# A change to a kernel

A Trainium2 kernel in Tile. Each change is traced through the code before it is run; then its result is given, and at the end why.

## The inputs

From the reference program:

~~~python
D_MODEL = 2048
BATCH = 1
SEQ = 256
DEPTH = 2
GRID_W = 64
N_MIXERS = 2
HEAD_DIM = 128
A_HEADS = 16
A_KV_HEADS = 4
ROPE_THETA = 10000.0
A_Q_BLOCK = 128
A_QKV_WIDTH = (A_HEADS + 2 * A_KV_HEADS) * HEAD_DIM
B_GROUPS = ((128, 1), (512, 4), (2048, 16))
B_HEADS_PER_GROUP = 8
B_Q_BLOCK = 64
B_WIDTH = len(B_GROUPS) * B_HEADS_PER_GROUP * HEAD_DIM
B_QKV_WIDTH = 3 * B_WIDTH
REL_BUCKETS = 32
REL_MAX_DISTANCE = 1024
D_FF = 5632
CONV_WIDTH = 3
EPS = 1e-6
NEG_INF = -1e30
N_A_LAYERS = (DEPTH + 1) // 2
N_B_LAYERS = DEPTH // 2
kernel_name = "hybrid_axial_gqa_dilated_convffn_encoder"
_drawn_inputs = setup_inputs
def setup_inputs(seed: int = 0) -> dict:
    key = jax.random.key(seed)
    ks = jax.random.split(key, 16)
    f32 = jnp.float32
    nrm = lambda k, shape, sc: jax.random.normal(k, shape, f32) * sc
    return {
        "x": jax.random.normal(ks[0], (BATCH, SEQ, D_MODEL), f32),
        "a_w_qkv": nrm(ks[1], (N_A_LAYERS, D_MODEL, A_QKV_WIDTH), D_MODEL ** -0.5),
        "a_w_o": nrm(ks[2], (N_A_LAYERS, A_HEADS * HEAD_DIM, D_MODEL), (A_HEADS * HEAD_DIM) ** -0.5),
        "a_q_gain": 1.0 + nrm(ks[3], (N_A_LAYERS, HEAD_DIM), 0.02),
        "a_k_gain": 1.0 + nrm(ks[4], (N_A_LAYERS, HEAD_DIM), 0.02),
        "b_w_qkv": nrm(ks[5], (N_B_LAYERS, D_MODEL, B_QKV_WIDTH), D_MODEL ** -0.5),
        "b_w_o": nrm(ks[6], (N_B_LAYERS, B_WIDTH, D_MODEL), B_WIDTH ** -0.5),
        "rel_bias": nrm(ks[7], (REL_BUCKETS, len(B_GROUPS) * B_HEADS_PER_GROUP), 0.5),
        "mix_norm": 1.0 + nrm(ks[8], (DEPTH, D_MODEL), 0.02),
        "ffn_norm": 1.0 + nrm(ks[9], (DEPTH, D_MODEL), 0.02),
        "w_up": nrm(ks[10], (DEPTH, D_MODEL, 2 * D_FF), D_MODEL ** -0.5),
        "conv_w": nrm(ks[11], (DEPTH, CONV_WIDTH, 2 * D_FF), CONV_WIDTH ** -0.5),
        "conv_b": nrm(ks[12], (DEPTH, 2 * D_FF), 0.01),
        "w_down": nrm(ks[13], (DEPTH, D_FF, D_MODEL), D_FF ** -0.5),
        "final_norm": 1.0 + nrm(ks[14], (D_MODEL,), 0.02),
    }
def setup_inputs(seed=0):
    import zlib
    import numpy as np
    out = dict(_drawn_inputs(seed))
    spreads = {}
    factors = {'a_q_gain': 8.0,
     'a_k_gain': 8.0,
     'mix_norm': 8.0,
     'conv_b': 5.507,
     'final_norm': 21.625,
     'ffn_norm': 4.929,
     'rel_bias': 3.565}
    for name, (base, spread) in spreads.items():
        noise = np.random.default_rng([zlib.crc32(name.encode()), seed]).standard_normal(out[name].shape)
        drawn = base * np.exp(spread * noise) if base else spread * noise
        out[name] = __import__('jax').numpy.asarray(drawn.astype(out[name].dtype))
    for name, factor in factors.items():
        out[name] = (out[name] * factor).astype(out[name].dtype)
    return out
~~~

## The kernel

This version passes the check below. Parts that the changes do not touch are left out, as marked.

~~~python
from contextlib import ExitStack
import concourse.bass as bass
import concourse.tile as tile
from concourse import mybir
from concourse._compat import with_exitstack
F32 = mybir.dt.float32
F32R = mybir.dt.float32r
AF = mybir.ActivationFunctionType
ALU = mybir.AluOpType
AX = mybir.AxisListType
P = 128
D = 2048
NT = 256
# ... lines 14 to 16 left out
NROW = 32 * NPAIR
HALVES = ((0, 6), (6, 11))
SCALE = 128.0 ** -0.5
NRAW, NHL = 4, 4
# ... lines 21 to 25 left out
def tile_encoder(ctx: ExitStack, tc: tile.TileContext, x, xT, w_a, w_ao, q_gain, k_gain, w_b, w_bo,
                 rel_bias, gains, w_up, conv, w_down, final_norm, rope, ident_c, onehot, out):
    nc = tc.nc
    PS = bass.MemoryType.PSUM
    cpool = ctx.enter_context(tc.tile_pool(name="cpool", bufs=1))
    hpool = ctx.enter_context(tc.tile_pool(name="hpool", bufs=1))
    spool = ctx.enter_context(tc.tile_pool(name="spool", bufs=1))
    small = ctx.enter_context(tc.tile_pool(name="small", bufs=2))
    accp = ctx.enter_context(tc.tile_pool(name="accp", bufs=4, space=PS))
    psp = ctx.enter_context(tc.tile_pool(name="psp", bufs=4, space=PS))
    dpool = ctx.enter_context(tc.tile_pool(name="dpool", bufs=1, space=bass.MemoryType.DRAM))
    ident = cpool.tile([P, P], F32, name="ident")
# ... lines 38 to 42 left out
    nc.gpsimd.memset(ones, 1.0)
    nc.scalar.dma_start(gain, gains)
    nc.scalar.activation(act0, nhalf, AF.Copy)
    nc.gpsimd.dma_start(ident, ident_c)
    h = hpool.tile([P, 2, D], F32, name="h")
    uid = [0]
    def nm(s):
        uid[0] += 1
        return f"{s}_{uid[0]}"
    def ps_tile():
        return psp.tile([P, 512], F32, tag="ps", name=nm("ps"))
    turn = [0]
    def copy(o, i):
        turn[0] ^= 1
        if turn[0]:
# ... lines 58 to 85 stand in the diff
            if pieces < 4 or i % 2 == 0:
                raws.append(spool.tile([P, 2, 512], F32, tag="raw", name=nm("raw"), bufs=NRAW))
            w = min(w, 1024)
            r = raws[-1].rearrange("p a c -> p (a c)")
            k = i % 2 if pieces == 4 else 0
            nc.sync.dma_start(r[:, k * w:(k + 1) * w], wap[:, i * w:(i + 1) * w])
            if mid is not None:
                mid(i)
        def mms(order):
            for m, kt in order:
                (wh, wl), j = hls[kt // 2], kt % 2
                xh, xl = lhs[4 * kg + kt][:2]
                st, sp = first and kt == 0, last and kt == 3
                c = slice(m * P, (m + 1) * P)
                nc.tensor.matmul(accs[m], xh[:, c], wh[:, j, :], start=st, stop=False)
# ... lines 101 to 103 left out
        for s in range(2):
            wh = spool.tile([P, 2, 512], F32R, tag="wh", name=nm("wh"), bufs=NHL)
            wl = spool.tile([P, 2, 512], F32R, tag="wl", name=nm("wl"), bufs=NHL)
            r = raws[s]
            with tc.high_priority(offset=AHEAD):
                for i in range(max(pieces // 2, 1)):
                    c = slice(i, i + 1) if pieces == 4 else slice(0, 2)
                    nc.scalar.activation(wh[:, c], r[:, c], AF.Copy)
                    nc.vector.tensor_tensor(wl[:, c], r[:, c], wh[:, c].bitcast(F32), ALU.subtract)
            hls.append((wh, wl))
            if not by_m:
                for kt in (2 * s, 2 * s + 1):
                    mms([(m, kt) for m in range(2)])
                    step(kt % 2 == 0)
        if by_m:
            mms([(m, kt) for m in range(2) for kt in range(4)])
    def new_acc():
        return [accp.tile([P, 512], F32, tag="acc", name=nm("acc")) for _ in range(2)]
    def project(w, n, lhs, kgs, by_m=False):
        accs = new_acc()
        for i, kg in enumerate(kgs):
            end = i == len(kgs) - 1
            feed(accs, lhs, kg, w[n, kg], i == 0, end, by_m and end)
        return accs
    def project_last(w, n, lhs, kgs, first_done, last_done):
        accs = new_acc()
        for i, kg in enumerate(kgs[:-2]):
            feed(accs, lhs, kg, w[n, kg], i == 0, False)
        tail = []
        for kg in kgs[-2:]:
            hls = []
            for i in range(2):
                raw, wh, wl = (spool.tile([P, 2, 512], dt, tag=t, name=nm(t), bufs=b)
                               for t, dt, b in (("raw", F32, NRAW), ("wh", F32R, NHL), ("wl", F32R, NHL)))
                nc.sync.dma_start(raw.rearrange("p a c -> p (a c)"), w[n, kg][:, i * 1024:(i + 1) * 1024])
                with tc.high_priority(offset=AHEAD):
                    nc.scalar.activation(wh, raw, AF.Copy)
                    nc.vector.tensor_tensor(wl, raw, wh.bitcast(F32), ALU.subtract)
                hls.append((wh, wl))
            tail.append((kg, hls))
        def mms(o, m, cols, kg, hls, first, last):
            for kt in range(4):
                (wh, wl), j = hls[kt // 2], kt % 2
                xh, xl = lhs[4 * kg + kt][:2]
                c = slice(m * P, (m + 1) * P)
                nc.tensor.matmul(o, xh[:, c], wh[:, j, cols], start=first and kt == 0, stop=False)
                nc.tensor.matmul(o, xh[:, c], wl[:, j, cols], start=False, stop=False)
                nc.tensor.matmul(o, xl[:, c], wh[:, j, cols], start=False, stop=last and kt == 3)
        for i, (kg, hls) in enumerate(tail):
            mms(accs[0], 0, slice(0, 512), kg, hls, False, i == 1)
        first_done(accs[0])
        mms(accs[1], 1, slice(0, 512), *tail[0], False, True)
        parts = []
        for a in range(2):
            o = ps_tile()[:, :NT]
# ... lines 159 to 169 stand in the diff
                    kg = kgs[i]
# ... lines 171 to 177 stand in the diff
        if lo is None:
            copy(hi, src)
            return
        nc.scalar.activation(hi, src, AF.Copy)
        nc.vector.tensor_tensor(lo, src, hi.bitcast(F32), ALU.subtract)
    def split_scaled(hi, lo, src, sc):
        nc.scalar.activation(hi, src, AF.Copy, scale=sc)
        if lo is None:
            return
        nc.vector.scalar_tensor_tensor(lo, src, sc, hi.bitcast(F32), ALU.mult, ALU.subtract)
    def mm3(o, lhsT, rhs, ls, rs, start, stop):
        (lh, ll), (rh, rl) = lhsT, rhs
        if ll is None:
            nc.tensor.matmul(o, lh[ls], rh[rs], start=start, stop=stop)
            return
        nc.tensor.matmul(o, lh[ls], rh[rs], start=start, stop=False)
        nc.tensor.matmul(o, lh[ls], rl[rs], start=False, stop=False)
        nc.tensor.matmul(o, ll[ls], rh[rs], start=False, stop=stop)
    def pair_tile(pool, shape, tag, bufs=1, whole=False):
        if whole:
            return pool.tile(shape, F32, tag=tag + "h", name=nm(tag), bufs=bufs), None
        return tuple(pool.tile(shape, F32R, tag=tag + c, name=nm(tag + c), bufs=bufs) for c in "hl")
    def new_hT(kt):
        t = hpool.tile([P, 2 * NT], F32R, tag=f"x{kt}", name=nm("xh"))
        return t[:, :NT], t[:, NT:], t
    def new_slot(kt):
        return (hpool.tile([P, NT], F32R, tag=f"ah{kt}", name=nm("ah")),
                hpool.tile([P, NT], F32R, tag=f"al{kt}", name=nm("al")))
    def new_slots(kts):
        return {kt: new_slot(kt) for kt in kts}
    def sumsq_cols(ss, n, junk):
        for m in range(2):
            nc.scalar.activation(junk(), h[:, m, n * 512:(n + 1) * 512], AF.Square,
                                 accum_out=ss[:, m, n:n + 1])
    def quad_tile(pool, tag, bufs=1):
        return pool.tile([P, 4, 8, 32], F32, tag=tag, name=nm("quad"), bufs=bufs)
    def wide_tile(pool, tag, bufs=1):
        return pool.tile([P, 8, P], F32, tag=tag, name=nm("wide"), bufs=bufs)
    def quad_T(quad, at, src):
        nc.vector.transpose(quad[:, :, at, :], src.rearrange("p (x c t) -> p c x t", c=4, t=32))
    def quad_move(o, quad, qcs=QC):
        for q, c in qcs:
            nc.gpsimd.tensor_copy(o[32 * c:32 * c + 32, :, 32 * q:32 * q + 32],
                                  quad[32 * q:32 * q + 32, c])
    def block_T(o, s, b, g):
        rows, cols = slice(32 * g, 32 * g + 32), slice(32 * b, 32 * b + 32)
# ... lines 224 to 226 left out
    def late_transpose(hT, n, g, pool, tag):
        def put(kt, src):
            hT[kt] = new_hT(kt)
            split_scaled(*hT[kt][:2], src, gain[:, g, kt:kt + 1])
# ... lines 231 to 242 left out
        src = h[:, :, n * 512:(n + 1) * 512]
        quad, o = quad_tile(space, *quad_tag), wide_tile(space, *wide_tag)
        for m in range(2):
            quad_T(quad, slice(m, 8, 2), src[:, m])
        quad_move(o, quad, BY_POOL)
        yield
        for q, c in BY_ACT:
            nc.scalar.activation(o[32 * c:32 * c + 32, :, 32 * q:32 * q + 32], quad[32 * q:32 * q + 32, c], AF.Copy)
        for q, c in BY_DVE:
            rows, cols = slice(32 * q, 32 * q + 32), slice(32 * c, 32 * c + 32)
            nc.vector.transpose(o[cols, :, rows].rearrange("p (j m) t -> p j m t", m=2),
                                src[rows].rearrange("p m (j c) -> p j m c", c=P)[:, :, :, cols])
# ... lines 255 to 260 left out
    def rsqrt_mean(dst, ss, n, eps=EPS):
        w = ss.shape[-1]
        ms = small.tile([P, w], F32, tag="ms", name=nm("ms"))
        nc.vector.tensor_scalar(ms, ss, 1.0 / n, eps, op0=ALU.mult, op1=ALU.add)
        nc.gpsimd.tensor_tensor(dst, ms, nhalf[:, :w], ALU.pow)
    warm = spool.tile([P, 2, 512], F32R, tag="wl", name="warm", bufs=NHL)
    nc.vector.memset(warm[:, 0, :].bitcast(F32), 0.0)
    wps = ps_tile()
    for _ in range(NWARM):
        nc.tensor.matmul(wps, warm[:, 0, :P], warm[:, 0, :], start=True, stop=True)
    def finish_rstd(ss):
        tot = small.tile([P, 2], F32, tag="tot", name=nm("tot"))
        nc.vector.tensor_reduce(tot, ss, axis=AX.X, op=ALU.add)
        rstd = small.tile([P, 2], F32, tag="rstd", name=nm("rstd"))
        rsqrt_mean(rstd, tot, D)
        return rstd
    def add_residual(accs, n):
        for m in range(2):
            hs = h[:, m, n * 512:(n + 1) * 512]
            nc.vector.tensor_tensor(hs, accs[m], hs, ALU.add)
    def new_ss():
        return small.tile([P, 2, 4], F32, tag="ss", name=nm("ss"))
    def junk_of(pool):
        return lambda: pool.tile([P, 512], F32, tag="junk", name=nm("junk"))
    def load_taps(l):
        cr = spool.tile([P, 3, P], F32, tag="cr", name=nm("cr"), bufs=1)
        cw = spool.tile([P, NROW], F32, tag="cw", name=nm("cw"), bufs=1)
# ... lines 288 to 298 left out
    def evac_scaled(pool, accs, rstd, bufs=2):
# ... lines 300 to 303 left out
    def ffn(l, hT, ss_in, cw, g_next, last, side=None):
        with tc.tile_pool(name=nm("fpool"), bufs=1) as fp:
            junk = junk_of(fp)
# ... lines 307 to 309 left out
            rstd = finish_rstd(ss_in)
            part = small.tile([P, 2], F32, tag="part", name=nm("part"), bufs=1)
# ... lines 312 to 338 left out
            def turned(s, u):
                quad = quad_tile(fp, "quad", 2)
# ... lines 341 to 354 left out
            def product(value):
                n, u, cv, cg, made, _, _ = value
# ... lines 357 to 369 left out
            def act_split(value):
                slots, k0 = value[5:]
                cv = value[2]
                for j in range(4):
                    hi, lo = slots[k0 + j]
                    tc.keep_in_program_order(nc.scalar.activation(hi, cv[:, j, :], AF.Copy))
                    nc.vector.tensor_tensor(lo, cv[:, j, :], hi.bitcast(F32), ALU.subtract)
                    if j == 1:
                        yield
            def flush(value):
                yield
                yield from product(value)
                yield
                yield
                yield from act_split(value)
            def next_u():
                us.append(us.pop(0))
                return us[0]
            kgs = list(range(4))
            for hf, (p0, p1) in enumerate(HALVES):
                slots = {}
                last_value = None
                for p in range(p0, p1):
                    k0 = 4 * (p - p0)
                    slots.update(new_slots(range(k0, k0 + 4)))
                    cg = fp.tile([P, 4, NT], F32, tag="cg", name=nm("cg"))
                    cv = fp.tile([P, 4, NT], F32, tag="cv", name=nm("cv"))
                    gate, value = (p, next_u(), cg), (NPAIR + p, next_u(), cv, cg, [], slots, k0)
                    def gate_done(accs, gate=gate, last_value=last_value):
                        start(gate_gen(accs, gate, last_value))
                    if p == 0:
                        va = project2(w_up[l], 0, NPAIR, hT, kgs, 1, gate_done)
                    else:
                        gate_done(project(w_up[l], p, hT, kgs))
                        va = project(w_up[l], NPAIR + p, hT, kgs)
                    start(value_gen(va, value, gate, last_value))
                    last_value = value
                    if p == 1 and side is not None:
                        spare.append(side())
                start(flush(last_value))
                def done(accs, n):
                    if hf == 1 and last:
                        for m in range(2):
                            cols = slice(n * 512, (n + 1) * 512)
                            hs = h[:, m, cols]
                            nc.vector.tensor_tensor(hs, accs[m], hs, ALU.add)
                            nc.scalar.activation(junk(), hs, AF.Square, accum_out=ss[:, m, n:n + 1])
                            nc.gpsimd.tensor_tensor(hs, hs, fin[:, cols], ALU.mult)
                        if n == 2:
                            nc.vector.tensor_reduce(part, ss[:, :, :3], axis=AX.X, op=ALU.add)
                            nc.vector.tensor_scalar(part, part, 1.0 / D, EPS, op0=ALU.mult, op1=ALU.add)
                        return
                    add_residual(accs, n)
                    if hf == 1:
                        sumsq_cols(ss, n, junk)
                        start(late_transpose(hTn, n, g_next, fp, "tT"))
                def square_into(hs, sc):
                    nc.vector.scalar_tensor_tensor(junk()[:, :hs.shape[-1]], hs, 1.0, hs, ALU.mult, ALU.mult,
                                                   accum_out=sc)
                def root(sc, base):
                    ms = small.tile([P, 1], F32, tag="ms", name=nm("ms"))
                    nc.vector.tensor_scalar(ms, sc, 1.0 / D, base, op0=ALU.mult, op1=ALU.add)
                    r = small.tile([P, 1], F32, tag="rstd", name=nm("rstd"))
# ... lines 433 to 435 left out
                def put(m, c0, c1, how, r):
                    hs = h[:, m, c0:c1]
                    if how == "fin":
                        nc.vector.scalar_tensor_tensor(hs, hs, r, fin[:, c0:c1], ALU.mult, ALU.mult)
                    elif how == "act":
                        nc.scalar.activation(hs, hs, AF.Copy, scale=r)
                    else:
                        nc.vector.tensor_scalar(hs, hs, r, None, op0=ALU.mult)
                def send(m, c0, c1, eng):
                    eng.dma_start(outv[m, :, c0:c1], h[:, m, c0:c1])
                def first_out(acc):
                    hs = h[:, 0, 1536:]
                    nc.vector.tensor_tensor(hs, acc, hs, ALU.add)
                    square_into(hs, ss[:, 0, 3:4])
                    r = root(ss[:, 0, 3:4], part[:, 0:1])
# ... lines 451 to 455 left out
                def last_out(acc, parts):
                    hs = h[:, 1, 1536:]
                    nc.vector.tensor_tensor(hs, acc, hs, ALU.add)
                    s2 = small.tile([P, 2], F32, tag="s2", name=nm("s2"), bufs=1)
                    ha, hb = hs[:, :NT], hs[:, NT:]
                    nc.vector.tensor_tensor(ha, parts[0], ha, ALU.add)
                    square_into(ha, s2[:, 0:1])
                    base = small.tile([P, 1], F32, tag="base", name=nm("base"), bufs=1)
                    nc.vector.tensor_scalar(base, s2[:, 0:1], 1.0 / D, part[:, 1:2], op0=ALU.mult, op1=ALU.add)
                    nc.gpsimd.tensor_tensor(ha, ha, fin[:, 1536:1536 + NT], ALU.mult)
                    nc.vector.tensor_tensor(hb, parts[1], hb, ALU.add)
# ... lines 467 to 469 left out
                    put(1, 512, 1024, "act", r)
                    send(1, 0, 512, nc.sync)
                    send(1, 512, 1024, nc.scalar)
                    put(1, 1024, 1536 + NT, "dve", r)
                    send(1, 1024, 1536, nc.sync)
                    put(1, 1536 + NT, 2048, "fin", r)
                    send(1, 1536, 2048, nc.sync)
                np_ = p1 - p0
                wd = w_down[l][:, p0:p1]
                done(project2(wd, 0, 1, slots, list(range(np_)), 1, lambda a: done(a, 0)), 1)
                for n in (2, 3):
                    if last and hf == 1 and n == 3:
                        project_last(wd, n, slots, list(range(np_)), first_out, last_out)
                    else:
# ... lines 484 to 496 stand in the diff
    def evac_split(pool, accs, rstd, whole=None):
        hi, lo = pair_tile(pool, [P, 2, 512], "v") if whole is None else (whole, None)
        for m in range(2):
            split_scaled(hi[:, m, :], lo if lo is None else lo[:, m, :], accs[m], rstd[:, m:m + 1])
        return hi, lo
    def heads_T(o, s):
        for hp in range(2):
            if hp:
                yield
            t = ps_tile()
            for j in range(2):
                for m in range(2):
                    i = 2 * hp + j
                    nc.tensor.transpose(t[:, j * NT + m * P:j * NT + (m + 1) * P],
                                        s[:, m, i * P:(i + 1) * P], ident)
            hi, lo = (v[:, 2 * hp:2 * hp + 2, :].rearrange("p a c -> p (a c)") for v in o)
            split(hi, lo, t)
    def heads_T_dve(o, s, pool, tag):
        hi, lo = o
        t = hi if lo is None else pool.tile([P, 4, NT], F32, tag=tag, name=nm("tT"))
        for b in range(4):
            if b:
                yield
            for g in range(4):
                block_T(t, s, b, g)
        if lo is not None:
# ... lines 523 to 529 stand in the diff
            gbs = ap.tile([P, 4, P], F32, tag="pTl", name="gbs", bufs=2)
            tabs = {}
            rstd = []
            def tables():
                nc.sync.dma_start(rp, rope)
# ... lines 535 to 542 stand in the diff
                        so = st[:, m, :].rearrange("p (f e c) -> p f e c", f=2, e=2)
                        si = rp[:, 1, m, :].rearrange("p (f e c) -> p f e c", f=2, e=2)
                        for e in range(2):
                            nc.gpsimd.tensor_tensor(so[:, :, e, :], si[:, :, e, :], gv[:, :, 1 - e, :], ALU.mult)
                    tabs[nme] = (ct, st)
            def load_xT(n):
                xt = ap.tile([P, 4, NT], F32, tag=("qTh", "qTl", "vh", "vl")[n], name=nm("xt"))
                def load(j0, j1):
                    nc.sync.dma_start(xt[:, j0:j1, :], xT[:, 4 * n + j0:4 * n + j1, :])
                def prep(j):
                    kt = 4 * n + j
                    hT[kt] = new_hT(kt)
                    split_scaled(*hT[kt][:2], xt[:, j, :], gain[:, 0, kt:kt + 1])
                if n > 0:
                    load(0, 4)
# ... lines 558 to 561 left out
                def mid(i):
# ... lines 563 to 565 left out
                return mid
            def load_x(n):
                nc.sync.dma_start(h[:, :, n * 512:(n + 1) * 512],
                                  x[:, n * 512:(n + 1) * 512].rearrange("(p m) c -> p m c", m=2))
                sumsq_cols(ss_in, n, junk)
            def hook(first_block, kg):
                if first_block and kg < 3:
                    return load_xT(kg)
                elif first_block:
                    load_x(2)
                    load_x(3)
                    rstd.append(finish_rstd(ss_in))
                elif kg == 0:
                    load_xT(3)
                elif kg == 1:
                    load_x(0)
                    tables()
                elif kg == 2:
                    load_x(1)
            def qk_post(accs, which, keep, scale=1.0):
                s = evac_scaled(ap, accs, rstd[0], 1)
                ct, st = tabs[which]
                ssq = small.tile([P, 8], F32, tag="ssq", name=nm("ssq"))
# ... lines 589 to 597 stand in the diff
                    st5 = st[:, m, :].rearrange("p (f e c) -> p f e c", f=2, e=2)
                    for e in range(2):
                        nc.gpsimd.tensor_tensor(t5[:, :, :, e, :], s5[:, :, :, 1 - e, :],
                                                st5[:, None, :, e, :].to_broadcast([P, 4, 2, 32]), ALU.mult)
                yield
# ... lines 603 to 609 stand in the diff
            kT = pair_tile(ap, [P, 4, NT], "kT")
            def k_gen(accs):
                keep = []
                yield from qk_post(accs, "k", keep)
                ro, rk = keep
                yield
                for m in range(2):
                    kv = ro[:, m, :].rearrange("p (a c) -> p a c", a=4)
# ... lines 618 to 624 stand in the diff
            start(turn)
            def attend(g, accs):
                keep = []
                yield from qk_post(accs, "q", keep, SCALE)
                ro, rq = keep
                rqv = rq.rearrange("p (m a) -> p m a", m=2)
                qT = pair_tile(ap, [P, 4, NT], "qT")
# ... lines 632 to 682 stand in the diff
            oc = lp.tile([P, 1024], F32, name="oc")
            nc.gpsimd.dma_start(oc, onehot)
            oh = lp.tile([P, 1024], F32R, name="oh")
            rb = lp.tile([P, 24], F32, name="rb")
            nc.gpsimd.memset(rb, 0.0)
            nc.gpsimd.memset(rb[32:33, :], -1e30)
            nc.gpsimd.dma_start(rb[:32, :], rel_bias)
            nc.gpsimd.tensor_copy(oh, oc)
            rh, rl = (lp.tile([P, 24], F32R, name=t) for t in ("rh", "rl"))
            nc.gpsimd.tensor_copy(rh, rb)
            nc.gpsimd.tensor_tensor(rl, rb, rh.bitcast(F32), ALU.subtract)
            ln = lp.tile([P, 1024], F32, name="ln")
            for c in range(2):
                for _ in range(2):
                    yield
                t = ps_tile()
                for part in (rh, rl):
                    nc.tensor.matmul(t[:24, :], part, oh[:, c * 512:(c + 1) * 512], start=part is rh, stop=part is rl)
# ... lines 701 to 703 left out
    def mixer_b(hT, ss_in):
        with tc.tile_pool(name="bpool", bufs=1) as bp:
            junk = junk_of(bp)
            next_space[0] = bp, ("stg", 2), ("vl", 1)
            drain(1)
            step()
            rstd = finish_rstd(ss_in)
            slots = {}
            kgs = list(range(4))
            btg = [bp.tile([P, 4, P], F32, name=f"btg{g}") for g in range(2)]
            def lines(first, start):
                return bass.AP(tensor=scr.tensor, offset=scr.offset + first * 1024 + start - (P - 1),
                               ap=[[1, P], [1024, 4], [1, P]])
            def biases(hf, g):
# ... lines 718 to 727 left out
                return [bt[:, None, i, ::-1].to_broadcast([P, 2, P]) for i in range(4)]
            cw, turn = load_taps(1)
            allp = slice(None)
            for hf in range(2):
                nmx = small.tile([P, 3, 8], F32, tag="nmx", name=nm("nmx"))
                lsum = small.tile([P, 3, 8], F32, tag="lsum", name=nm("lsum"))
                nmv = nmx.rearrange("p g (m a) -> p g m a", m=2)
                probs = []
                e = small.tile([P, 3, 8], F32, tag="e", name=nm("e"))
                def k_gen(accs, kT):
                    ks = evac_scaled(bp, accs, rstd)
                    yield
                    yield
                    yield from heads_T_dve(kT, ks, bp, "vl")
                def s_gen(g, accs, kT, bts, nmx=nmx, lsum=lsum, nmv=nmv, probs=probs, e=e):
                    qs = evac_scaled(bp, accs, rstd)
                    qT = pair_tile(bp, [P, 4, NT], "qT", 1, g > 0)
                    yield
                    yield
                    yield from heads_T_dve(qT, qs, bp, "vl")
                    W = NT if g == 0 else P
                    for i in range(4):
                        yield
                        s = ps_tile()
                        for m in range(2):
                            ks_ = (allp, i) if g == 0 else (allp, i, slice(m * P, (m + 1) * P))
                            mm3(s[:, m * W:(m + 1) * W], qT, kT, (allp, i, slice(m * P, (m + 1) * P)), ks_,
                                True, True)
                        lg = bp.tile([P, 2, NT], F32, tag="lg", name=nm("lg"), bufs=2)
# ... lines 757 to 760 left out
                        nc.vector.scalar_tensor_tensor(lgb, sv, SCALE, bts[i], ALU.mult, ALU.add)
                        nc.vector.tensor_reduce(nmv[:, g, :, i], lgv, axis=AX.X, op=ALU.max, negate=True)
                        sl = (2 * g + 1) * 4 + i
                        if g == 0:
                            pr = [hpool.tile([P, NT], F32, tag=f"a{c}{sl}", name=nm("pr")) for c in "hl"]
                        else:
                            pt = hpool.tile([P, NT], F32, tag=f"ah{sl}", name=nm("pr"))
                            pr = [pt[:, :P], pt[:, P:], pt]
                        for m in range(2):
                            c = 4 * m + i
                            nc.scalar.activation(pr[m], lg[:, m, :W], AF.Exp, bias=nmx[:, g, c:c + 1],
                                                 accum_out=lsum[:, g, c:c + 1])
                        probs.append(pr)
                    if g < 2:
                        return
                    mn = small.tile([P, 8], F32, tag="mn", name=nm("mn"))
                    nc.vector.tensor_tensor(mn, nmx[:, 0, :], nmx[:, 1, :], ALU.min)
                    nc.vector.tensor_tensor(mn, mn, nmx[:, 2, :], ALU.min)
                    nc.vector.tensor_tensor(e, mn[:, None, :].to_broadcast([P, 3, 8]), nmx, ALU.subtract)
                    nc.scalar.activation(e, e, AF.Exp)
                    nc.vector.tensor_tensor(lsum, lsum, e, ALU.mult)
                    nc.vector.tensor_tensor(mn, lsum[:, 0, :], lsum[:, 1, :], ALU.add)
                    nc.vector.tensor_tensor(mn, mn, lsum[:, 2, :], ALU.add)
                    nc.vector.reciprocal(mn, mn)
                    nc.vector.tensor_tensor(e, e, mn[:, None, :].to_broadcast([P, 3, 8]), ALU.mult)
                vs = {}
                def value_stage(hf=hf, probs=probs, e=e, vs=vs):
                    turned, pTs, outs = {}, {}, {}
                    def turn_heads(quad, n, heads, first):
                        for i in heads:
                            if n < 2:
                                pr, at = probs[i], 4 * (i - first)
                                for m in range(2):
                                    nc.vector.tensor_scalar(pr[m], pr[m], e[:, 0, 4 * m + i:4 * m + i + 1], None,
                                                            op0=ALU.mult)
                                    quad_T(quad, slice(at + m, at + 4, 2), pr[m])
                            else:
                                pr = probs[4 * (n - 1) + i][2]
# ... lines 799 to 813 left out
                    def round_head(i):
                        pTs[i] = hi, lo = pair_tile(bp, [P, 2 * NT], "pT", 2)
                        src = turned.pop((0, i))
                        tc.keep_in_program_order(nc.scalar.activation(hi, src, AF.Copy))
                        nc.vector.tensor_tensor(lo, src, hi.bitcast(F32), ALU.subtract)
                    def times_v(g, heads):
                        for i in heads:
                            if i % 2 == 0:
                                outs[g] = ps_tile()
                            o = outs[g][:, i % 2 * NT:(i % 2 + 1) * NT]
                            pT = pTs.pop(i) if g == 0 else turned.pop((g, i))
                            for kt in range(2):
                                sel = (allp, kt, slice(i * P, (i + 1) * P))
                                if g == 0:
                                    mm3(o, vs[g], pT, sel, (allp, slice(kt * NT, (kt + 1) * NT)), kt == 0, kt == 1)
                                else:
                                    nc.tensor.matmul(o[:, kt * P:(kt + 1) * P], vs[g][0][sel],
                                                     pT[:, kt * P:(kt + 1) * P], start=True, stop=True)
                        for i in heads:
                            sl = (2 * g + hf) * 4 + i
                            slots[sl] = new_slot(sl)
                            split(*slots[sl], outs[g][:, i % 2 * NT:(i % 2 + 1) * NT])
                    yield
                    for n in range(2):
                        quad = new_quad()
# ... lines 839 to 843 left out
                    for n in (2, 3):
                        i = 2 * (n - 2)
                        quad = new_quad()
# ... lines 847 to 864 left out
                for g in range(3):
                    bts = biases(hf, g)
                    ka = project(w_b, 6 * g + 2 + hf, hT, kgs)
                    kT = pair_tile(bp, [P, 4, NT], "kT", 1, g > 0)
# ... lines 869 to 879 left out
    hT, ss, cw = mixer_a()
    hT, ss = ffn(0, hT, ss, cw, 2, False, bias_lines)
    hT, ss, cw = mixer_b(hT, ss)
# ... lines 883 to 897 left out
    for half, pos in ((0, t // 64), (1, t % 64)):
# ... lines 899 to 912 left out
    return rope, np.eye(P, dtype=np.float32), oh
# ... lines 914 to 916 left out
def kernel(**inputs):
# ... lines 918 to 948 left out
    for name, v in ins:
        v = np.ascontiguousarray(v)
        arrays[f"in_{name}_dram"] = v
        args.append(nc.dram_tensor(f"in_{name}_dram", v.shape, mybir.dt.from_np(v.dtype), kind="ExternalInput").ap())
    args.append(nc.dram_tensor("out_0_dram", (NT, D), F32, kind="ExternalOutput").ap())
# ... lines 954 to 957 left out
~~~

## The check

Each version is built for the chip and then run in the instruction-level simulator with its race detector on. The run must end, and the outputs must be finite and agree with the reference within bounds. A version can fail by a data race, a semaphore race, a deadlock, NaN or inf, wrong values, a read of memory that it has not written, or a refusal by the build. The simulator fills memory that was never written with NaN and refuses most reads of bytes that still belong to an earlier tile. Tile gives a tile its slot at its first write; tiles of one tag take their slots in the order in which the code first writes them, while other ready work may be reordered; a deadlock over slots is found when the kernel is built.

## Change 1, to the kernel above

~~~diff
--- before.py
+++ after.py
@@ -58,28 +58,25 @@
             nc.scalar.activation(o, i, AF.Copy)
         else:
             nc.vector.tensor_copy(o, i)
-    pending, spare = [], []
-    half = [False]
+    pending, spare, beside = [], [], []
     def start(gen):
         if next(gen, StopIteration) is not StopIteration:
             pending.append(gen)
     def step(mid=False):
-        if mid and not half[0]:
+        if mid:
+            beside[:] = [g for g in beside if next(g, StopIteration) is not StopIteration]
             return
-        half[0] = False
         while pending:
-            at = next(pending[0], StopIteration)
-            if at is not StopIteration:
-                half[0] = at == "half"
+            if next(pending[0], StopIteration) is not StopIteration:
                 return
             pending.pop(0)
-        if mid:
-            return
         if spare and next(spare[0], StopIteration) is StopIteration:
             spare.pop(0)
     def drain(keep=0):
-        while len(pending) > keep:
-            step()
+        while len(pending) > keep or beside:
+            step(True)
+            if len(pending) > keep:
+                step()
     def feed(accs, lhs, kg, wap, first, last, by_m=False, pieces=1, mid=None):
         raws, w = [], 2048 // pieces
         for i in range(max(pieces, 2)):
@@ -159,11 +156,12 @@
             mms(o, 1, slice(a * NT, (a + 1) * NT), *tail[1], True, True)
             parts.append(o)
         last_done(accs[1], parts)
-    def project2(w, n0, n1, lhs, kgs, late, first_done, hook=None):
+    def project2(w, n0, n1, lhs, kgs, late, first_done, hook=None, cuts=()):
         a0, a1 = new_acc(), new_acc()
-        early = len(kgs) - late
-        for k, part in enumerate((range(early), range(early, len(kgs)))):
-            if k == 1:
+        cuts = (0, *cuts, len(kgs) - late, len(kgs))
+        for c0, c1 in zip(cuts, cuts[1:]):
+            part, end = range(c0, c1), c1 == len(kgs)
+            if end:
                 drain()
             for accs, n in ((a0, n0), (a1, n1)):
                 for i in part:
@@ -171,7 +169,7 @@
                     mid = hook and hook(n == n0, kg)
                     feed(accs, lhs, kg, w[n, kg], i == 0, i == len(kgs) - 1,
                          pieces=4 if hook and i < 2 else 2 if hook else 1, mid=mid)
-                if k == 1 and n == n0:
+                if end and n == n0:
                     first_done(a0)
         return a1
     def split(hi, lo, src):
@@ -484,13 +482,13 @@
                         done(project(wd, n, slots, list(range(np_))), n)
             assert not spare
         return hTn, ss
-    def out_proj(w, slots, kgs, late, g_next, junk, pool, tag):
+    def out_proj(w, slots, kgs, late, g_next, junk, pool, tag, cuts=()):
         hTn, ss = {}, new_ss()
         def done(accs, n):
             add_residual(accs, n)
             sumsq_cols(ss, n, junk)
             start(late_transpose(hTn, n, g_next, pool, tag))
-        done(project2(w, 0, 1, slots, kgs, late, lambda a: done(a, 0)), 1)
+        done(project2(w, 0, 1, slots, kgs, late, lambda a: done(a, 0), None, cuts), 1)
         for n in (2, 3):
             done(project(w, n, slots, kgs), n)
         return hTn, ss
@@ -523,7 +521,7 @@
             split(hi, lo, t)
     def mixer_a():
         with tc.tile_pool(name="apool", bufs=1) as ap:
-            junk = junk_of(ap)
+            junk = lambda: ap.tile([P, 512], F32, tag="pr", name=nm("junk"), bufs=2)
             hT, ss_in = {}, new_ss()
             kgs = list(range(4))
             rp = ap.tile([P, 2, 2, P], F32, tag="pTh", name="rp", bufs=2)
@@ -535,8 +533,11 @@
                 for i, (nme, g) in enumerate((("k", k_gain), ("q", q_gain))):
                     gb = gbs[:, i, :]
                     nc.sync.dma_start(gb, g.partition_broadcast(P))
-                    ct = ap.tile([P, 2, P], F32, name="ct_" + nme)
-                    st = ap.tile([P, 2, P], F32, name="st_" + nme)
+                    if nme == "k":
+                        both = ap.tile([P, 8, P], F32, tag="wide", name="tab_k")
+                        ct, st = both[:, :2], both[:, 2:4]
+                    else:
+                        ct, st = (ap.tile([P, 2, P], F32, name=t + "_q") for t in ("ct", "st"))
                     gv = gb.rearrange("p (f e c) -> p f e c", f=2, e=2)
                     for m in range(2):
                         nc.gpsimd.tensor_tensor(ct[:, m, :], rp[:, 0, m, :], gb, ALU.mult)
@@ -589,9 +590,10 @@
                 r = small.tile([P, 8], F32, tag="rqk", name=nm("rqk"), bufs=3)
                 ro = ap.tile([P, 2, 512], F32, tag="ro", name=nm("ro"))
                 t2 = ap.tile([P, 2, 512], F32, tag="t2", name=nm("t2"))
-                sq = ap.tile([P, 2, 512], F32, tag="sq", name=nm("sq"))
                 for m in range(2):
-                    nc.scalar.activation(sq[:, m, :], accs[m], AF.Square, scale=rstd[0][:, m:m + 1])
+                    for a in range(4):
+                        nc.scalar.activation(junk()[:, :P], accs[m][:, a * P:(a + 1) * P], AF.Square,
+                                             scale=rstd[0][:, m:m + 1], accum_out=ssq[:, 4 * m + a:4 * m + a + 1])
                 rv, sv = (t.rearrange("p m (a c) -> p m a c", a=4) for t in (ro, s))
                 for m in range(2):
                     t5, s5 = (t[:, m, :].rearrange("p (a f e c) -> p a f e c", a=4, f=2, e=2) for t in (t2, s))
@@ -603,7 +605,6 @@
                 nc.vector.tensor_tensor(rv, sv, ct[:, :, None, :].to_broadcast([P, 2, 4, P]), ALU.mult)
                 yield
                 nc.vector.tensor_tensor(ro, ro, t2, ALU.add)
-                nc.vector.tensor_reduce(ssq, sq.rearrange("p m (a c) -> p (m a) c", a=4), axis=AX.X, op=ALU.add)
                 rsqrt_mean(r, ssq, P * scale * scale, EPS / (scale * scale))
                 keep.extend((ro, r))
             slots = new_slots(range(16))
@@ -618,7 +619,7 @@
                     nc.vector.tensor_tensor(kv, kv, rk[:, 4 * m:4 * m + 4, None].to_broadcast([P, 4, P]),
                                             ALU.mult)
                 yield
-                yield from heads_T_dve(kT, ro, ap, "sq")
+                yield from heads_T_dve(kT, ro, ap, "t2")
             va = project2(w_a, 4, 5, hT, kgs, 1, lambda a: start(k_gen(a)), hook)
             v = evac_split(ap, va, rstd[0])
             cw, turn = load_taps(0)
@@ -632,51 +633,82 @@
                 yield
                 for _ in heads_T(qT, ro):
                     pass
-                prs, pTs, ots = {}, {}, {}
-                for k in range(6):
-                    yield
-                    if k < 4:
-                        i = k
-                        s = ps_tile()
-                        for m in range(2):
-                            mm3(s[:, m * NT:(m + 1) * NT], qT, kT,
-                                (slice(None), i, slice(m * P, (m + 1) * P)), (slice(None), g), True, True)
-                        mx = small.tile([P, 2], F32, tag="mx", name=nm("mx"), bufs=3)
-                        nc.vector.tensor_reduce(mx, s.rearrange("p (m c) -> p m c", m=2), axis=AX.X,
-                                                op=ALU.max, negate=True)
-                        nc.vector.tensor_tensor(mx, mx, rqv[:, :, i], ALU.mult)
-                        pr = ap.tile([P, 2, NT], F32, tag="pr", name=nm("pr"), bufs=2)
-                        l = small.tile([P, 2], F32, tag="l", name=nm("l"), bufs=3)
-                        for m in range(2):
-                            nc.scalar.activation(pr[:, m, :], s[:, m * NT:(m + 1) * NT], AF.Exp,
-                                                 bias=mx[:, m:m + 1], scale=rq[:, 4 * m + i:4 * m + i + 1],
-                                                 accum_out=l[:, m:m + 1])
-                        nc.vector.reciprocal(l, l)
-                        nc.gpsimd.tensor_tensor(pr, pr, l[:, :, None].to_broadcast([P, 2, NT]), ALU.mult)
-                        prs[i] = pr
-                    yield "half"
-                    if 1 <= k < 5:
-                        i = k - 1
-                        pr = prs.pop(i)
-                        t = ps_tile()
-                        for m in range(2):
-                            for kt in range(2):
-                                nc.tensor.transpose(t[:, kt * NT + m * P:kt * NT + (m + 1) * P],
-                                                    pr[:, m, kt * P:(kt + 1) * P], ident)
-                        pTs[i] = pair_tile(ap, [P, 2 * NT], "pT", 2)
-                        split(pTs[i][0], pTs[i][1], t)
-                    if k >= 2:
-                        i = k - 2
-                        pT = pTs.pop(i)
-                        ot = ps_tile()[:, :NT]
+                prs = []
+                for i in range(4):
+                    yield
+                    s = ps_tile()
+                    for m in range(2):
+                        mm3(s[:, m * NT:(m + 1) * NT], qT, kT,
+                            (slice(None), i, slice(m * P, (m + 1) * P)), (slice(None), g), True, True)
+                    mx = small.tile([P, 2], F32, tag="mx", name=nm("mx"), bufs=3)
+                    nc.vector.tensor_reduce(mx, s.rearrange("p (m c) -> p m c", m=2), axis=AX.X,
+                                            op=ALU.max, negate=True)
+                    nc.vector.tensor_tensor(mx, mx, rqv[:, :, i], ALU.mult)
+                    pr = ap.tile([P, 2, NT], F32, tag="pr", name=nm("pr"), bufs=2)
+                    l = small.tile([P, 2], F32, tag="l", name=nm("l"), bufs=3)
+                    for m in range(2):
+                        nc.scalar.activation(pr[:, m, :], s[:, m * NT:(m + 1) * NT], AF.Exp,
+                                             bias=mx[:, m:m + 1], scale=rq[:, 4 * m + i:4 * m + i + 1],
+                                             accum_out=l[:, m:m + 1])
+                    nc.vector.reciprocal(l, l)
+                    nc.gpsimd.tensor_tensor(pr, pr, l[:, :, None].to_broadcast([P, 2, NT]), ALU.mult)
+                    prs.append(pr)
+                    if i % 2:
+                        how = by_transfer if (g, i) != (3, 3) else by_identity
+                        gen = how(g, i - 1, prs[i - 1:])
+                        next(gen)
+                        beside.append(gen)
+            def times_v(g, i, pTs):
+                ot = ps_tile()
+                for j in range(2):
+                    if j:
+                        yield
+                    o = ot[:, j * NT:(j + 1) * NT].rearrange("p (m c) -> p m c", m=2)
+                    pT = tuple(t.rearrange("p (m k) c -> p k m c", m=2) for t in pTs[j])
+                    for kt in range(2):
+                        mm3(o, v, pT, (slice(None), kt, slice(g * P, (g + 1) * P)), (slice(None), kt), kt == 0, kt == 1)
+                    split(*slots[4 * g + i + j], ot[:, j * NT:(j + 1) * NT])
+            def new_pT():
+                return pair_tile(ap, [P, 4, P], "pT", 2)
+            def by_transfer(g, i, prs):
+                quad = quad_tile(ap, "quad")
+                for j in range(2):
+                    yield
+                    quad_T(quad, slice(4 * j, 4 * j + 4), prs[j].rearrange("p m c -> p (m c)"))
+                there = dpool.tile([P, 4, 256], F32, tag="there", name=nm("there"), bufs=3)
+                nc.gpsimd.dma_start(there, quad.rearrange("p c x t -> p c (x t)"))
+                yield
+                yield
+                o = ap.tile([P, 4, 8, 32], F32, tag="wide", name=nm("wide"))
+                for c in range(4):
+                    nc.gpsimd.dma_start(o[32 * c:32 * c + 32].rearrange("a q x t -> a q (x t)"),
+                                        bass.AP(tensor=there.tensor, offset=there.offset + 256 * c,
+                                                ap=[[1024, 32], [32768, 4], [1, 256]]))
+                yield
+                yield
+                pTs = [new_pT() for _ in range(2)]
+                for j in range(2):
+                    src = o[:, :, 4 * j:4 * j + 4, :]
+                    hi, lo = (t.rearrange("p x (q t) -> p q x t", q=4) for t in pTs[j])
+                    nc.scalar.activation(hi, src, AF.Copy)
+                    nc.vector.tensor_tensor(lo, src, hi.bitcast(F32), ALU.subtract)
+                yield
+                yield from times_v(g, i, pTs)
+            def by_identity(g, i, prs):
+                pTs = []
+                for j in range(2):
+                    yield
+                    t = ps_tile().rearrange("p (x c) -> p x c", c=P)
+                    for m in range(2):
                         for kt in range(2):
-                            mm3(ot, v, pT, (slice(None), kt, slice(g * P, (g + 1) * P)),
-                                (slice(None), slice(kt * NT, (kt + 1) * NT)), kt == 0, kt == 1)
-                        hi, lo = slots[4 * g + i]
-                        split(hi, lo, ot)
+                            nc.tensor.transpose(t[:, 2 * m + kt, :], prs[j][:, m, kt * P:(kt + 1) * P], ident)
+                    pTs.append(new_pT())
+                    split(*pTs[j], t)
+                yield
+                yield from times_v(g, i, pTs)
             for g in range(4):
                 start(attend(g, project(w_a, g, hT, kgs)))
-            return *out_proj(w_ao, slots, kgs, 1, 1, junk, ap, "sq"), cw
+            return *out_proj(w_ao, slots, kgs, 1, 1, junk, ap, "t2", (2,)), cw
     scr = dpool.tile([24, 1024], F32, name="scr")
     def bias_lines():
         with tc.tile_pool(name="lpool", bufs=1) as lp:
~~~

### Trace

1. The hunks, in order.
- `step`/`drain`: the `"half"` protocol goes. A list `beside` holds generators advanced only by `step(True)`.
- `project2`: gains `cuts`, splitting the kg range into more parts. `out_proj` passes `(2,)` from mixer_a.
- `junk` of mixer_a: moves to tag `pr`, bufs 2. The `junk` and `sq` tags of `ap` go.
- tables: `ct`/`st` for k become slices of one tile of tag `wide`.
- `qk_post`: eight Square activations with `accum_out` into `ssq`.
- `k_gen` and `out_proj`: scratch tag `sq` becomes `t2`.
- `attend`: computes four `pr` tiles; pairs go to `by_transfer` (DVE blocks, DRAM `there` bufs 3, DMA back into `wide`) or, for the last pair, to `by_identity`.

2. Scheduler. `feed` calls `step(kt % 2 == 0)`: each feed gives True, False, True, False. That is two pending steps and two beside steps, called pairs below. Generators in `beside` never append to `beside`, so rebuilding the list in a comprehension loses nothing. `drain` loops until both lists meet their bound. Closes.

3. Does `t2` create a slot cycle? `t2` has one buffer. If attend(0) wrote its `t2` before `k_gen` wrote the `heads_T_dve` scratch, then attend(0)'s `ro` would wait on `k_gen`'s reads of the old `ro`, which would wait on `t2`: a deadlock. Count the yields. `k_gen` starts in `first_done`, stopping after its `t2` writes. Pair 1 does `rv`; pair 2 does the add and keep; pair 3 does the `kv` multiplications; pair 4 does the first `block_T`, the scratch's first write. Attend(0) starts after one feed of `a1` and four feeds of `project`, which is 10 pairs. 4 precedes 10, so the cycle does not form. In `out_proj`, `late_transpose` starts only after `drain()`, so every attend has finished with `t2`.

4. Are the slots written before `out_proj` reads them? With `k_gen` finishing at pair 7, `turn` has pairs 7 to 10. Its body is left out, so its length is not known. With it done by 10, attend(0) occupies pairs 11–17: Y2, qT, `heads_T`, then i=0 at 14, i=1 at 15, i=2 at 16, i=3 at 17. Its transfer generators are created at 15 and 17.
A `by_transfer` generator needs eight True steps after creation: quad_T, quad_T plus `there`, idle, `o` DMA, idle, pTs, times_v j=0, j=1. Generator 0 runs 16–23 and generator 1 runs 18–25. Attend(1), started after 18, gives 24–31 and 26–33. Attend(2), started after 26, gives 32–39 and 34–41. Attend(3), started after 34, creates at 39 and 41.

5. `project2` in `out_proj` has cuts `(0, 2, 3, 4)`. The first part reads kg 0 and 1 (slots 0–7) from pair 35; the last writer ended at 33. The second part reads kg 2 (slots 8–11) from pair 43; the last writer ended at 41. The third part starts with `drain()`, which finishes the group 3 generators. Each project offers eight pending steps against seven needed, so a somewhat longer `turn` is partly absorbed. The reads follow the writes in program order.

6. `pr` slots, two. Within an attend, pr0 and pr1 fill both. pr2 is written at pair 16, after the True step of 16 has read pr0; pr3 at 17, after pr1 was read. The junk tiles of attend(1) come after pair 18. pr2 was read at 18, while pr3's `quad_T` is traced at 19, after the junk. Could a junk wait on pr3 form a cycle? That `quad_T` needs only pr3 and a `quad` already holding its slot, nothing written by the junk. Tile can emit it first. Sizes agree: 512 fp32 each.

7. `quad`, `wide`, `pT` chains. `quad` is freed by the `there` DMA. The `o` DMAs of generator n wait for the splits of n-1, those for `times_v` of n-2, all traced at least two attends earlier. `wide` is first the k tables, consumed by `qk_post` of k long before pair 19. `pT` has two buffers: generator 0 reads its second at 23 before generator 1 writes at 23, by list order. The exception is the last pair: `by_identity` writes pTs at 42 and 43 and reads them at 44 and 45, while generator 6 writes two at 45, listed before it. Generator 6's second pT waits for the matmul of generator 7's j=1, whose PSUM tile was first written at 44 and which needs nothing from generator 6. No cycle.

8. Data movement. `quad[32q+a, c, x, t]` holds `pr[32q+t, 128x+32c+a]`. `there` stores row 32q+a with stride 1024, and c at 256. The read `offset + 256 * c` with `[[1024, 32], [32768, 4], [1, 256]]` puts (32q+a, c) at partition 32c+a, column q. Its last element is 768 + 31744 + 98304 + 255 = 131071, the final element of 128×1024. So `o[key, q, x, t]` has query 32q+t, and `"p x (q t) -> p q x t"` lines up. x = 2m+kt, matching `"p (m k) c -> p k m c"` and `t[:, 2 * m + kt, :]` in `by_identity`. The DMAs' SBUF sides take partitions from dim 0, as the Trainium skill requires.

9. Is `there` ordered through a hand-built AP? The AP uses `there.tensor` and `there.offset`, the form that `lines` uses for `scr`. Tile tracks accesses by tensor history; the write is traced at T2 and the reads at T4. Nothing printed shows the handle being lost, though this is the least visible point.

10. PSUM. In `times_v` both heads share one bank. The j=1 `start=True` clears that bank's bits, but the Trainium skill says bits, not data, are cleared, and j=0's accumulation is complete by then. Tile serializes the split's read against the next matmul in that bank. Transposes in `by_identity` are fp32 to fp32, and nothing accumulates over them.

11. `qk_post`: `ssq[:, 4 * m + a]` covers all eight columns, in the order that the old `(m a)` reduce gave. ScalarE reads PSUM with a per-partition scale and an accumulator output, which is legal. Both inputs of the `lo` subtraction start at partition 0.

12. Space. Gone: `sq` 4096, `junk` 2048, `ct_k`/`st_k` 2048 = 8192 bytes. Added at most: `quad` 4096 and `wide` 4096 = 8192. `[P, 4, P]` for pT equals the old `[P, 2 * NT]`. No growth.

13. Weighing. The riskiest new access is `out_proj` reading slots 8–11 at pair 43, closed by generator 5 ending at pair 41 (`yield from times_v(g, i, pTs)`). The `t2` cycle is closed by pair 4 before pair 10. The residue is the unseen length of `turn` and the tracking of the raw DRAM AP. The forecast is a pass.

Verdict before the run: it passes the check (chance of passing: 80 in 100).

### Result

The version passed the check.

## Why change 1 passed

A near version read memory that it had not written, or went out of bounds:

~~~text
RuntimeError: Attempt to read data for sbuf tensor ah_19_123 (id: 32) accessed memory that's uninitialized
~~~

From that version to this one:

~~~diff
--- before.py
+++ after.py
@@ -157,9 +157,10 @@
             parts.append(o)
         last_done(accs[1], parts)
-    def project2(w, n0, n1, lhs, kgs, late, first_done, hook=None):
+    def project2(w, n0, n1, lhs, kgs, late, first_done, hook=None, cuts=()):
         a0, a1 = new_acc(), new_acc()
-        early = len(kgs) - late
-        for k, part in enumerate((range(early), range(early, len(kgs)))):
-            if k == 1:
+        cuts = (0, *cuts, len(kgs) - late, len(kgs))
+        for c0, c1 in zip(cuts, cuts[1:]):
+            part, end = range(c0, c1), c1 == len(kgs)
+            if end:
                 drain()
             for accs, n in ((a0, n0), (a1, n1)):
@@ -169,5 +170,5 @@
                     feed(accs, lhs, kg, w[n, kg], i == 0, i == len(kgs) - 1,
                          pieces=4 if hook and i < 2 else 2 if hook else 1, mid=mid)
-                if k == 1 and n == n0:
+                if end and n == n0:
                     first_done(a0)
         return a1
@@ -482,5 +483,5 @@
             assert not spare
         return hTn, ss
-    def out_proj(w, slots, kgs, late, g_next, junk, pool, tag):
+    def out_proj(w, slots, kgs, late, g_next, junk, pool, tag, cuts=()):
         hTn, ss = {}, new_ss()
         def done(accs, n):
@@ -488,5 +489,5 @@
             sumsq_cols(ss, n, junk)
             start(late_transpose(hTn, n, g_next, pool, tag))
-        done(project2(w, 0, 1, slots, kgs, late, lambda a: done(a, 0)), 1)
+        done(project2(w, 0, 1, slots, kgs, late, lambda a: done(a, 0), None, cuts), 1)
         for n in (2, 3):
             done(project(w, n, slots, kgs), n)
@@ -655,13 +656,16 @@
                     if i % 2:
                         how = by_transfer if (g, i) != (3, 3) else by_identity
-                        beside.append(how(g, i - 1, prs[i - 1:]))
+                        gen = how(g, i - 1, prs[i - 1:])
+                        next(gen)
+                        beside.append(gen)
             def times_v(g, i, pTs):
                 ot = ps_tile()
                 for j in range(2):
+                    if j:
+                        yield
                     o = ot[:, j * NT:(j + 1) * NT].rearrange("p (m c) -> p m c", m=2)
                     pT = tuple(t.rearrange("p (m k) c -> p k m c", m=2) for t in pTs[j])
                     for kt in range(2):
                         mm3(o, v, pT, (slice(None), kt, slice(g * P, (g + 1) * P)), (slice(None), kt), kt == 0, kt == 1)
-                    yield
                     split(*slots[4 * g + i + j], ot[:, j * NT:(j + 1) * NT])
             def new_pT():
@@ -705,5 +709,5 @@
             for g in range(4):
                 start(attend(g, project(w_a, g, hT, kgs)))
-            return *out_proj(w_ao, slots, kgs, 1, 1, junk, ap, "t2"), cw
+            return *out_proj(w_ao, slots, kgs, 1, 1, junk, ap, "t2", (2,)), cw
     scr = dpool.tile([24, 1024], F32, name="scr")
     def bias_lines():
~~~

A slot tile is read by `out_proj` as soon as a feed's matmuls are written. Its writer, the `split` in `times_v`, may still sit in an unfinished generator, and only a slot written earlier in the program has data. The code decides this; the message shows the failure.

In the pair count, with `turn` finished by pair 10 (its body is left out), generator 4 (slots 8, 9) is created at pair 31 and generator 5 (slots 10, 11) at 33. Here `next(gen)` primes each, so slots 8 to 11 are written at pairs 38 to 41. The cut `(2,)` delays the first read of kg 2 to pair 43.

The near version lacks all three edits. Its unprimed generator loses one True step, and the `yield` before `split` loses another, so slot 8 is written at pair 40. Without the cut, kg 2 is read from pair 39. The message names `ah_19_123`; counting `nm` calls from `ps` and `ss`, `ah_19` is likely slot 8, the first read of kg 2. Priming and the moved `yield` without the cut would leave slot 10, written in pair 40, read in pair 40 before its True step; not run.

On a chip. No chip run of this version is shown, and a pass in the simulator leaves that open.

The trace in hindsight. The forecast was right. Steps 4 and 5 decided it: generator 5 ends at pair 41 and kg 2 is first read at 43. Both recount correctly, as do the sums of steps 8 and 12.

Step 7 is false in "all traced at least two attends earlier": the `o` DMAs of generator 2 wait for the splits of generator 1, one attend earlier, and those of 3 for the splits of 2, in the same attend. No cycle follows.

Steps 4 and 5 rested on the left-out `turn`. The pass settles, for the simulator, the doubt of step 9 about the raw DRAM access pattern and the length of `turn`.

To carry over. When a change defers a tile's write through generators that are stepped between matmuls, count the steps from creation to that write and compare them with the first traced read. Count the priming step and each `yield` separately.
